# A change to a kernel

A Trainium2 kernel in raw Bass. Each change is traced through the code before it is run; then its result is given, and at the end why.

## The inputs

From the reference program:

~~~python
D_MODEL = 1024
BATCH = 1
SEQ = 256
DEPTH = 2
DEC_BATCH = 8
DEC_SEQ = 1
PAST_LEN = 1024
PAGE_SIZE = 128
BRANCH_W = D_MODEL // 2
HEAD_DIM = 64
ROPE_THETA = 500000.0
EPS = 1e-6
NEG = -1e30
FORCE = 1e9
Q_BLOCK = 128
HG_HEADS = 4
HG_K = BRANCH_W // HG_HEADS
HG_V = BRANCH_W // HG_HEADS
HG_CHUNK = 64
DSA_HEADS = BRANCH_W // HEAD_DIM
DSA_KV_HEADS = 2
IDX_HEADS = 8
IDX_DIM = 64
DSA_TOPK = 256
NSA_HEADS = BRANCH_W // HEAD_DIM
NSA_KV_HEADS = 2
CMP_BLOCK = 32
CMP_STRIDE = 16
CMP_HIDDEN = HEAD_DIM
SEL_BLOCK = 64
SEL_TOPN = 16
WINDOW = 512
DSA_KV_W = DSA_KV_HEADS * HEAD_DIM
NSA_KV_W = NSA_KV_HEADS * HEAD_DIM
IN_SPLITS = (
    HG_HEADS * HG_K, HG_HEADS * HG_K, HG_HEADS * HG_V, BRANCH_W,
    DSA_HEADS * HEAD_DIM, DSA_KV_W, DSA_KV_W, IDX_HEADS * IDX_DIM, IDX_DIM, IDX_HEADS, BRANCH_W,
    NSA_HEADS * HEAD_DIM, NSA_KV_W, NSA_KV_W, NSA_KV_W, NSA_KV_W, NSA_KV_W, NSA_KV_W, NSA_HEADS * 3, BRANCH_W,
    D_MODEL, D_MODEL, D_MODEL,
)
def setup_inputs(seed: int = 0) -> dict:
    key = jax.random.key(seed)
    ks = jax.random.split(key, 20)
    nrm = lambda k, shape, scale: scale * jax.random.normal(k, shape, jnp.float32)
    n_pages = PAST_LEN // PAGE_SIZE
    n_used = DEC_BATCH * n_pages
    n_phys = n_used + (n_used + 3) // 4
    page_table = jax.random.permutation(ks[2], n_phys)[:n_used].reshape(DEC_BATCH, n_pages).astype(jnp.int32)
    wc = min(WINDOW, PAST_LEN)
    return {
        'x_prompt': nrm(ks[0], (BATCH, SEQ, D_MODEL), 1.0),
        'x_sample': nrm(ks[1], (DEC_BATCH, DEC_SEQ, D_MODEL), 1.0),
        'cache_kv': nrm(ks[3], (DEPTH, n_phys, PAGE_SIZE, CACHE_W), 1.0),
        'page_table': page_table,
        'state_win': nrm(ks[4], (DEPTH, DEC_BATCH, wc, WIN_W), 1.0),
        'state_hgrn': nrm(ks[5], (DEPTH, DEC_BATCH, HG_HEADS, HG_K, HG_V), 0.3),
        'norm_g': 1.0 + nrm(ks[6], (DEPTH, D_MODEL), 0.02),
        'w_in': nrm(ks[7], (DEPTH, D_MODEL, IN_COLS), D_MODEL ** -0.5),
        'hgrn_lb_logits': nrm(ks[8], (DEPTH, HG_HEADS * HG_K), 0.5),
        'hgrn_onorm_g': 1.0 + nrm(ks[9], (DEPTH, HG_HEADS * HG_V), 0.02),
        'dsa_qk_norm_g': 1.0 + nrm(ks[10], (DEPTH, 2, HEAD_DIM), 0.02),
        'dsa_idx_k_norm_g': 1.0 + nrm(ks[11], (DEPTH, IDX_DIM), 0.02),
        'nsa_qk_norm_g': 1.0 + nrm(ks[12], (DEPTH, 4, HEAD_DIM), 0.02),
        'nsa_cmp_pe': nrm(ks[13], (DEPTH, 2, CMP_BLOCK, HEAD_DIM), 0.1),
        'nsa_cmp_w1': nrm(ks[14], (DEPTH, 2, CMP_BLOCK * HEAD_DIM, CMP_HIDDEN), (CMP_BLOCK * HEAD_DIM) ** -0.5),
        'nsa_cmp_b1': nrm(ks[15], (DEPTH, 2, CMP_HIDDEN), 0.01),
        'nsa_cmp_w2': nrm(ks[16], (DEPTH, 2, CMP_HIDDEN, HEAD_DIM), CMP_HIDDEN ** -0.5),
        'w_branch': nrm(ks[17], (DEPTH, 3, BRANCH_W, D_MODEL), BRANCH_W ** -0.5),
        'w_out': nrm(ks[18], (DEPTH, D_MODEL, D_MODEL), D_MODEL ** -0.5),
    }
def setup_inputs(seed=0):
    import zlib
    import numpy as np
    out = dict(_drawn_inputs(seed))
    spreads = {}
    factors = {'hgrn_onorm_g': 5.776,
     'dsa_qk_norm_g': 7.088,
     'dsa_idx_k_norm_g': 6.094,
     'nsa_qk_norm_g': 4.405,
     'nsa_cmp_pe': 5.228,
     'nsa_cmp_b1': 43.758}
    for name, (base, spread) in spreads.items():
        noise = np.random.default_rng([zlib.crc32(name.encode()), seed]).standard_normal(out[name].shape)
        drawn = base * np.exp(spread * noise) if base else spread * noise
        out[name] = jnp.asarray(drawn.astype(out[name].dtype))
    for name, factor in factors.items():
        out[name] = (out[name] * factor).astype(out[name].dtype)
    return out
~~~

## The kernel

This version passes the check below. Parts that the changes do not touch are left out, as marked.

~~~python
import numpy as np
import concourse.bass as bass
from concourse import mybir
from contextlib import ExitStack
F32 = mybir.dt.float32
I32 = mybir.dt.int32
ALU = mybir.AluOpType
ACT = mybir.ActivationFunctionType
AXX = mybir.AxisListType.X
D = 1024
LP = 256
NS = 8
LT = LP + NS
DEPTH = 2
PAST = 1024
PAGE = 128
NPG = PAST // PAGE
# ... lines 18 to 22 left out
CB, CS = 32, 16
NCP = (LP - CB) // CS + 1
NCS = (PAST - CB) // CS + 1
SB = 64
NSEL = PAST // SB + 1
# ... lines 28 to 32 left out
ROWS = NS * NH
# ... lines 34 to 41 left out
Z_IQ, Z_DQ, Z_NQ, Z_IK, Z_DK, Z_NCK, Z_NSK, Z_NWK, Z_NCV, Z_IW, Z_NBG, Z_HF, Z_HQ = (
    0, 4, 8, 12, 13, 14, 15, 16, 17, 18, 19, 20, 24)
NZ = 28
# ... lines 45 to 74 left out
GATE_JOBS = [(n, j) for n in GATES for j in range(2)]
# ... lines 76 to 115 left out
def constants():
# ... lines 117 to 151 left out
    cs, ss = np.arange(NCS) * CS, np.arange(NSEL) * SB
# ... lines 153 to 166 left out
def hybrid_step(nc, x_prompt, x_sample, cache_kv, page_table, state_win, state_hgrn, norm_g, w_in,
# ... lines 168 to 171 left out
    with ctx:
        def sb(name, shape, dt=F32):
            return ctx.enter_context(nc.sbuf_tensor(name, shape, dt))
        def sem(name):
            return ctx.enter_context(nc.semaphore(name))
# ... lines 177 to 184 left out
        Y = sb("Y", [128, 3, 4, LT])
# ... lines 186 to 196 left out
        gho = sb("gho", [128, 4])
# ... lines 198 to 204 left out
        pt = sb("pt", [1, NS * NPG], I32)
        st = sb("st", [128, 64])
        spare = sb("spare", [128, 1])
        epsb = sb("epsb", [128, 1])
# ... lines 209 to 211 left out
        def at(off, *shape, rows=128):
            n = int(np.prod(shape))
            assert off + n <= ARENA, (off, shape)
            v = arena[0:rows, off:off + n]
            if len(shape) == 2:
                v = v.rearrange("p (a b) -> p a b", a=shape[0])
            if len(shape) == 3:
                v = v.rearrange("p (a b c) -> p a b c", a=shape[0], b=shape[1])
            if len(shape) == 4:
                v = v.rearrange("p (a b c d) -> p a b c d", a=shape[0], b=shape[1], c=shape[2])
            return v
        Z = at(0, NZ, LT)
# ... lines 224 to 231 stand in the diff
        acc = at(12960, 384)
        msk = at(13728, 384)
        QI = at(13344, 4 * 80)
        iwS = at(13664, NS)[0:ROWS]
# ... lines 236 to 244 left out
        S = at(14112, NS, 4, 128)
# ... lines 246 to 249 left out
        kT = at(23360, 4, LT)
        fT = at(24416, 4, LT)
# ... lines 252 to 293 left out
        ident, head_ones, ones, rot = K("ident"), K("head_ones"), K("ones"), K("rot")
        lvl = K("levels").rearrange("p (l t) -> p l t", l=8).bitcast(I32)
        causal = K("causal")
        ps = ctx.enter_context(nc.psum_tensor("ps", [128, 8, 512], F32))
        all_steps = []
        class Steps:
            def __init__(self, name, steps, lead=0):
                self.sem, self.steps, self.done, self.lead = sem(name), list(steps), 0, lead
                self.n = len(self.steps)
                all_steps.append(self)
            def __call__(self, r, step):
                return r * self.n + (self.steps.index(step) + 1 + self.lead * self.n)
            def before(self, r, step):
                assert self.lead
                return r * self.n + (self.steps.index(step) + 1)
            def mark(self, step):
                assert self.steps[self.done % len(self.steps)] == step, (step, self.steps, self.done)
                self.done += 1
                return 1
        consts_in, x_in, pages_in, small_in = sem("consts_in"), sem("x_in"), sem("pages_in"), sem("small_in")
        w1_in = sem("w1_in")
        S_in, gsel_in, v_in = sem("S_in"), sem("gsel_in"), [sem(f"v_in{i}") for i in range(2)]
        slab_in = [sem(f"slab_in{i}") for i in range(NSLOT)]
        ik_in = [[sem(f"ik_in{u}{i}") for i in range(2)] for u in range(2)]
        page_in = [[sem(f"page_in{i}{e}") for e in range(2)] for i in range(4)]
        win_in, rows_out, hg_out, y_out, win_out = ([sem(f"win_in{i}") for i in range(2)], sem("rows_out"), sem("hg_out"), sem("y_out"),
                                                    sem("win_out"))
        init_done, windows = sem("init_done"), sem("windows")
        x_ready = sem("x_ready")
        lb_v, lb_a = sem("lb_v"), sem("lb_a")
        proj_ready, proj_free = sem("proj_ready"), sem("proj_free")
        norm_a = Steps("norm_a", ["rstd"])
        norm_v = Steps("norm_v", ["diag", "small"] + [f"hT {k}" for k in range(KD)])
        norm_p = Steps("norm_p", ["small"] + [f"xT {k}" for k in range(KD)])
        grp_a = Steps("grp_a", ["sq k", "rs k", "sq dq", "rs dq", "sq nq", "rs nq"])
        grp_p = Steps("grp_p", ["rot iq", "ss k", "rot k", "ss dq", "rot dq", "ss nq", "rot nq"])
        grp_v = Steps("grp_v", ["zr iq", "zn k", "zr k", "zn dq", "zr dq", "zn nq", "zr nq"])
        rows_p = Steps("rows_p", ["rows"])
        rows_a = Steps("rows_a", ["rows"])
        pidx_p = Steps("pidx_p", ["iw"] + [f"dot {h}" for h in range(NH)])
        pidx_a = Steps("pidx_a", ["iw"] + [f"relu {h}" for h in range(NH)])
        pidx_v = Steps("pidx_v", [f"acc {h}" for h in range(NH)] + ["mask"])
        sidx_v = Steps("sidx_v", ["qf", "iwd", "iws", "new", "left out"])
        sidx_p = Steps("sidx_p", ["iwb", "flat"])
        sidx_a = Steps("sidx_a", ["new", "relu", "flat"])
# ... lines 339 to 354 stand in the diff
        cp_a = Steps("cp_a", ["hb 0", "hb 1", "hid 0", "hid 1", "out 0", "out 1", "e", "t", "nb"])
        pg_p = Steps("pg_p", sum([[f"T {w}"] + [f"s {w - 1}"] * (w > 0) for w in range(NW)], []) + [f"s {NW - 1}"])
        pg_a = Steps("pg_a", sum([[f"K {w}"] + [f"C {w}"] * (w % NU < 4) for w in range(NW)], []))
        pg_v = Steps("pg_v", [f"C {w}" for w in range(NW) if w % NU < 4])
        GR = list(range(NS // 2))
        dc_p = Steps("dc_p", sum([[f"h {g}", f"w {g}"] for g in GR[:-1]], [])
# ... lines 361 to 374 left out
        seq_cols = slice(LP, LT)
# ... lines 376 to 445 left out
        def _(sp):
            sp.dma_start(cst[:, :], const).then_inc(consts_in, 16)
            sp.dma_start(xp[:, :, :], x_prompt[0].rearrange("(t p) d -> p t d", t=2)).then_inc(x_in, 16)
            sp.dma_start(xs[:, :], x_sample.rearrange("s o d -> s (o d)")).then_inc(x_in, 16)
            for i in range(DEPTH):
                sp.dma_start(lbl[:, i, :], hgrn_lb_logits[i].rearrange("(h k) -> k h", h=4)).then_inc(x_in, 16)
            sp.dma_start(pt[:, :], page_table.rearrange("(o a) b -> o (a b)", o=1)).then_inc(pages_in, 16)
            sp.wait_ge(pages_in, 16)
            sp.wait_ge(init_done, 2)
            for l in range(DEPTH):
                l1 = bass.ds(l, 1)
                def send(name):
                    slot = SLOT_AT[name][0]
                    at_ = STREAM.index(name)
                    if at_ >= NSLOT:
                        old = STREAM[at_ - NSLOT]
                        if old in SLAB_OF:
                            sp.wait_ge(proj_ready, l * NJOB + LAST_JOB[old])
                        else:
                            sp.wait_ge(ga_p.sem, ga_p(l, LAST_USE[old]))
                    for dst, src in slab_sources(name, l):
                        sp.dma_start(dst, src).then_inc(slab_in[slot], 16)
                sp.wait_ge(x_ready, l + 1)
                sp.dma_start(gx[:, :], norm_g[l1, :].rearrange("a (p k) -> p (a k)", k=KD)).then_inc(small_in, 16)
                sp.dma_start(gho[:, :], hgrn_onorm_g[l1, :].rearrange("a (h v) -> v (a h)", h=4)).then_inc(small_in, 16)
                sp.dma_start(gains_row[0:2, :], dsa_qk_norm_g[l1].rearrange("a g d -> (a g) d")).then_inc(small_in, 16)
                sp.dma_start(gains_row[2:3, :], dsa_idx_k_norm_g[l1]).then_inc(small_in, 16)
                sp.dma_start(gains_row[3:7, :], nsa_qk_norm_g[l1].rearrange("a g d -> (a g) d")).then_inc(small_in, 16)
                sp.dma_start(pe_row[:, :, :], nsa_cmp_pe[l1].rearrange("a k s d -> s (a k) d")).then_inc(small_in, 16)
                sp.dma_start(b1[0:HD, :], nsa_cmp_b1[l1].rearrange("a k d -> d (a k)")).then_inc(small_in, 16)
                for i, (kv, c) in enumerate(((0, 0), (0, HD), (1, 0))):
                    sp.dma_start(w2[:, i, c:c + HD], nsa_cmp_w2[l, kv]).then_inc(small_in, 16)
# ... lines 478 to 492 left out
                sp.wait_ge(sidx_p.sem, sidx_p(l, "flat"))
                for h in range(4):
                    sp.dma_start(S[:, :, h, :], state_hgrn[l1, :, h].rearrange("a s k v -> k (a s) v")).then_inc(S_in, 16)
                for name in GATES[3:] + STREAM[len(SLABS):len(SLABS) + 3]:
                    send(name)
                for kv in range(2):
# ... lines 499 to 505 stand in the diff
                for s in range(NS):
                    load_keys(sp, l, s, 0, pages)
                    sw = state_win[l1, bass.ds(s, 1), :, :].rearrange("a b (t p) c -> p (a b t) c", t=4)
                    if s >= 2:
                        sp.wait_ge(pg_p.sem, pg_p(l, f"T {(s - 2) * NU + 4}"))
                    sp.dma_start(kws[:, s % 2, :, :], sw[:, :, 0:128]).then_inc(win_in[s % 2], 16)
                    if s < 4:
                        load_values(sp, l, s, 0, pages)
                sp.wait_ge(dc_p.sem, dc_p(l, "h 3"))
# ... lines 515 to 518 left out
            sp.wait_ge(y_out, 32)
        @block.gpsimd
        def _(pool):
# ... lines 522 to 527 left out
            for l in range(DEPTH):
                l1 = bass.ds(l, 1)
# ... lines 530 to 536 left out
                for t in range(2):
                    pool.dma_start(one(p_rows[l1, 0, t * 128:t * 128 + 128, :]), row[:, t, :]).then_inc(rows_out, 16)
                    pool.dma_start(one(p_win[l1, 0, t * 128:t * 128 + 128, :]), wrow[:, t, :]).then_inc(rows_out, 16)
                pool.dma_start(one(s_rows[l1, :, 0, :]), row[0:NS, 2, :]).then_inc(rows_out, 16)
                pool.dma_start(one(s_win[l1, :, WIN - 1, :]), wrow[0:NS, 2, :]).then_inc(rows_out, 16)
                pool.dma_start(s_win[l1, :, 0:WIN - 1, :].rearrange("a s w c -> (a s) w c"),
                               state_win[l1, :, 1:WIN, :].rearrange("a s w c -> (a s) w c")).then_inc(win_out, 16)
                pool.wait_ge(hg_a.sem, hg_a(l, "sfin"))
                pool.dma_start(p_hgrn[l1, 0].rearrange("a h k v -> k (a h) v"), cb[:, :, 0:128]).then_inc(hg_out, 16)
                pool.wait_ge(hg_v.sem, hg_v(l, "sn 3"))
                pool.dma_start(s_hgrn[l1].rearrange("a s h k v -> k (a s) h v"), S[:, :, :, :]).then_inc(hg_out, 16)
                for u, h2 in enumerate(halves):
                    for kv, z in enumerate((Z_NCK, Z_NCV)):
                        for g, h in enumerate(halves):
                            nc.gpsimd.tensor_copy(XP[h2, kv, :, g * NPB:(g + 1) * NPB],
                                                  Z[h, z, 0:LP].rearrange("p (n t u) -> p t n u", t=ST, u=2)[:, :, :, u])
                        nc.gpsimd.tensor_copy(XP[h2, kv, :, 2 * NPB:], peT[h2, kv, :].rearrange("p (k t u) -> p t k u", t=ST, u=2)[:, :, :, u])
                pool.drain().then_inc(windows, 1)
                pool.wait_ge(cp_v.sem, cp_v(l, "prompt done"))
                pool.wait_ge(rows_out, l * 96 + 96)
# ... lines 557 to 560 left out
                        window_values(pool, l, s)
                pool.wait_ge(dc_p.sem, dc_p(l, "h 3"))
                for s in range(4, NS):
                    load_values(pool, l, s, 1, pages)
                    window_values(pool, l, s)
            pool.wait_ge(rows_out, DEPTH * 96)
            pool.wait_ge(win_out, DEPTH * 16)
            pool.wait_ge(hg_out, DEPTH * 32)
            pool.wait_ge(x_ready, DEPTH + 1)
            pool.dma_start(y_prompt[0].rearrange("(t p) d -> p t d", t=2), xp[:, :, :]).then_inc(y_out, 16)
            pool.dma_start(y_sample.rearrange("s o d -> s (o d)"), xs[:, :]).then_inc(y_out, 16)
            pool.wait_ge(y_out, 32)
        def is_T(job):
            return job[0] != "V"
        @block.tensor
        def _(pe):
# ... lines 577 to 580 left out
            for l in range(DEPTH):
# ... lines 582 to 622 left out
                def group(step):
                    kind, name = step.split()
                    z, n, normed, _ = GROUPS[name]
                    if kind == "ss":
                        prev = {"k": "iq", "dq": "k", "nq": "dq"}[name]
                        pe.wait_ge(grp_a.sem, grp_a(l, f"sq {name}"))
# ... lines 629 to 631 left out
                        last.then_inc(grp_p.sem, grp_p.mark(f"ss {name}"))
# ... lines 633 to 708 left out
                gates = iter(GATE_JOBS)
                Zq = Z[:, Z_HQ:Z_HQ + 4, :]
                pe.wait_ge(hg_v.sem, hg_v(l, "f"))
# ... lines 712 to 715 left out
                last.then_inc(hg_p.sem, hg_p.mark("a diag"))
                for i in range(8):
                    pe.wait_ge(hg_v.sem, hg_v(l, f"m {i}"))
                    b = 4 if i % 2 == 0 else 2
                    m = M_[:, i % 2, :].rearrange("p (h t) -> p h t", h=4)
                    if i < 7:
                        pe.wait_ge(hg_v.sem, hg_v(l, f"a {i - 2}" if i >= 2 else "a diag"))
# ... lines 723 to 729 left out
                    last.then_inc(hg_p.sem, hg_p.mark(f"a {i}"))
                    project(*next(gates))
                project(*next(gates))
                pe.wait_ge(hg_v.sem, hg_v(l, "a 6"))
                pe.wait_ge(hg_a.sem, hg_a(l, "far"))
                pe.wait_ge(proj_free, l * NJOB + JOB_AT["hi1", 0] + 4)
                for h in range(4):
                    c = slice(h * 128, h * 128 + 128)
                    mm(ps[:, 6, c], HV[:, 0, c], AT[:, 0, h, :], start=True, stop=True)
                    mm(ps[:, 7, c], HV[:, 0, c], AT[:, 2, h, :], start=True, stop=False)
                    last = mm(ps[:, 7, c], HV[:, 1, c], AT[:, 1, h, :], start=False, stop=True)
                last.then_inc(hg_p.sem, hg_p.mark("o"))
                project(*next(gates))
                pe.wait_ge(hg_v.sem, hg_v(l, "m 8"))
                kf = M_[:, 0, :].rearrange("p (h t) -> p h t", h=4)
                for t in range(2):
# ... lines 746 to 751 stand in the diff
                for h in range(4):
                    c = slice(h * 128, h * 128 + 128)
                    mm(ps[:, 4, c], kft[:, 0, c], HV[:, 0, c], start=True, stop=False)
# ... lines 755 to 778 stand in the diff
                    for j in range(4):
# ... lines 780 to 792 stand in the diff
                    x1 = SX[:, u % 2, 512:1536].rearrange("p (j s) -> p j s", j=4)
                    for j in range(4):
                        c = slice(j * 128, j * 128 + 128)
                        nc.tensor.transpose(ps[:, b, c], x0[:, j, :], ident)
                        nc.tensor.transpose(ps[:, b + 1, c], x1[:, j, 0:128], ident)
# ... lines 798 to 805 stand in the diff
                    mm(ps[:, 7, :], values(a, 1), PT[:, 2, :], start=False, stop=True).then_inc(at_p.sem, at_p.mark(f"o {u}"))
                pe.wait_ge(at_v.sem, at_v(l, "ev 5"))
                pe.wait_ge(windows, l + 1)
                pe.wait_ge(w1_in, l * 64 + 64)
                for kv in range(2):
                    for t in range(ST):
                        last = mm(ps[:, kv, 0:2 * NPB + 2], w1[:, kv, t, :], XP[:, kv, t, :], start=(t == 0), stop=(t == ST - 1))
                    last.then_inc(cp_p.sem, cp_p.mark(f"h {kv}"))
# ... lines 814 to 839 left out
                for i in range(12):
                    if i >= 4:
                        pe.wait_ge(cp_v.sem, cp_v(l, f"gb {i - 4}"))
                    mm(ps[:, i % 4, 0:LT], gsel[0:24, i, :], nbs[0:24, :], start=True, stop=True).then_inc(cp_p.sem, cp_p.mark(f"gb {i}"))
                pe.wait_ge(cp_v.sem, cp_v(l, "prompt done"))
# ... lines 845 to 858 left out
                def compress(g, part):
                    kv = part // 2
# ... lines 861 to 873 left out
                for w in range(NW):
# ... lines 875 to 889 left out
                    else:
                        pe.wait_ge(win_in[s % 2], (l * 4 + s // 2 + 1) * 16)
# ... lines 892 to 914 left out
                pe.wait_ge(dc_a.sem, dc_a(l, "scores"))
# ... lines 916 to 976 left out
                        pe.wait_ge(dc_v.sem, dc_v(l, "ev"))
# ... lines 978 to 1000 left out
        def _(act):
            A = nc.scalar.activation
            def copy(out, in_, scale=1.0):
                return A(out, in_, ACT.Copy, scale=scale)
# ... lines 1005 to 1011 left out
            for l in range(DEPTH):
# ... lines 1013 to 1024 left out
                def evacuate(name, only=None):
                    for j, job in enumerate(SLAB_OF[name][2]):
# ... lines 1027 to 1031 left out
                        if name[:2] == "hf":
                            A(fT[:, job[1] - Z_HF, :], src, ACT.Sigmoid)
                            A(kT[:, job[1] - Z_HF, :], src, ACT.Sigmoid, scale=-1.0).then_inc(proj_free, 1)
                            continue
                        if job[0] == "Y":
                            copy(Y[:, job[1] // 4, job[1] % 4, :], src).then_inc(proj_free, 1)
                            continue
                        if job[1] in SQUARES and job[0] == "T":
                            b, i, group = SQUARES[job[1]]
                            copy(Z[:, job[1], :], src)
                            A(SQ[b][:, i, :], src, ACT.Square).then_inc(proj_free, 1)
                            if job[1] == (Z_NWK if group == "k" else GROUPS[group][0] + 3):
                                act.drain().then_inc(grp_a.sem, grp_a.mark(f"sq {group}"))
                            continue
                        if job[0] == "T":
                            A(Z[0:job[3], job[1], :], src, ACT.Silu if name[:2] == "hq" else ACT.Copy).then_inc(proj_free, 1)
# ... lines 1048 to 1050 left out
                        copy(dst[:, 0:2, o:o + w], ps[:, n % 2, :].rearrange("p (t c) -> p t c", t=2)[:, :, 0:w]).then_inc(proj_free, 1)
                        act.wait_ge(proj_ready, l * NJOB + (n + 2))
                        copy(dst[0:NS, 2, o:o + w], ps[0:NS, (n + 1) % 2, 0:w]).then_inc(proj_free, 1)
                def roots(name):
                    n = GROUPS[name][1]
                    act.wait_ge(grp_p.sem, grp_p(l, f"ss {name}"))
                    A(T1[:, 0:n, :], ps[:, 2:2 + n, 0:LT], ACT.Ln, bias=epsb[:, :])
                    act.drain()
                    A(T1[:, 0:n, :], T1[:, 0:n, :], ACT.Exp, scale=-0.5).then_inc(grp_a.sem, grp_a.mark(f"rs {name}"))
# ... lines 1060 to 1077 left out
                copy(iwP, ps[:, 2, 0:2 * NH].rearrange("p (t h) -> p t h", t=2), IW_SCALE).then_inc(pidx_a.sem, pidx_a.mark("iw"))
# ... lines 1079 to 1082 left out
                for h in range(NH):
# ... lines 1084 to 1086 left out
                    A(RL[:, h % 2, :], ps[:, 4 + h % 2, 0:384], ACT.Relu).then_inc(pidx_a.sem, pidx_a.mark(f"relu {h}"))
# ... lines 1088 to 1099 left out
                act.drain().then_inc(hg_a.sem, hg_a.mark("gates"))
                evacuate("hi0")
                act.wait_ge(skey_p.sem, skey_p(l, "dot 3"))
                A(RI.rearrange("p (b c) -> p b c", b=2), ps[0:ROWS, 6:8, :], ACT.Relu).then_inc(sidx_a.sem, sidx_a.mark("relu"))
                evacuate("hi1")
                act.wait_ge(sidx_p.sem, sidx_p(l, "flat"))
                copy(work[:, 0:PAST].rearrange("p (b c) -> p b c", b=2), ps[0:NS, 2:4, :]).then_inc(sidx_a.sem, sidx_a.mark("flat"))
                gates = iter(GATE_JOBS)
                act.wait_ge(hg_v.sem, hg_v(l, "f"))
                A(D_, fT[:, :, 0:LP], ACT.Ln).then_inc(hg_a.sem, hg_a.mark("ln"))
                DE = (E_, D_)
                for i in range(9):
                    act.wait_ge(hg_v.sem, hg_v(l, f"d {i}"))
                    A(DE[i % 2], DE[i % 2], ACT.Exp).then_inc(hg_a.sem, hg_a.mark(f"e {i}"))
                    if i:
                        evacuate(*next(gates))
                act.wait_ge(hg_p.sem, hg_p(l, "a 7"))
                copy(AT[:, 2, :, :], ps[:, 6, :].rearrange("p (h t) -> p h t", h=4)).then_inc(hg_a.sem, hg_a.mark("far"))
                evacuate(*next(gates))
                act.wait_ge(hg_p.sem, hg_p(l, "o"))
                for t in range(2):
                    last = copy(HO[:, :, t * 128:t * 128 + 128], ps[:, 6 + t, :].rearrange("p (h t) -> p h t", h=4))
                last.then_inc(hg_a.sem, hg_a.mark("o"))
# ... lines 1123 to 1142 stand in the diff
                    act.wait_ge(at_v.sem, at_v(l, f"s {u}"))
                    x0 = SX[:, u % 2, 0:512].rearrange("p (j s) -> p j s", j=4)
                    x1 = SX[:, u % 2, 512:1536].rearrange("p (j s) -> p j s", j=4)
                    c = 8 * (u % 2)
                    for j in range(4):
                        A(x0[:, j, :], x0[:, j, :], ACT.Exp, bias=st[:, c + j:c + j + 1], accum_out=sa[:, c + j:c + j + 1])
# ... lines 1149 to 1163 stand in the diff
                silu_gates(slice(2, 3))
                for kv in range(2):
                    act.wait_ge(cp_v.sem, cp_v(l, f"sum {kv}"))
                    A(hidP[:, kv, :], hS[:, kv, 0:2 * NPB], ACT.Silu, bias=hbias[0:HD, kv:kv + 1]).then_inc(cp_a.sem, cp_a.mark(f"hid {kv}"))
                for kv in range(2):
                    act.wait_ge(cp_p.sem, cp_p(l, f"out {kv}"))
                    if kv == 0:
# ... lines 1171 to 1173 left out
                    last.then_inc(cp_a.sem, cp_a.mark(f"out {kv}"))
                act.wait_ge(cp_v.sem, cp_v(l, "s"))
                A(SC, SC, ACT.Exp).then_inc(cp_a.sem, cp_a.mark("e"))
                act.wait_ge(cp_p.sem, cp_p(l, "t"))
                copy(PTC[0:NCP].rearrange("p h t -> p (h t)").rearrange("p (b c) -> p b c", b=4), ps[0:NCP, 0:4, :]).then_inc(cp_a.sem, cp_a.mark("t"))
                A(nbs[0:24, :], Z[32:56, Z_IW, :], ACT.Exp, scale=-1.0).then_inc(cp_a.sem, cp_a.mark("nb"))
                def shift(g):
                    act.wait_ge(dc_p.sem, dc_p(l, f"h {g}"))
                    copy(hbd, ps[HD:128, 7, :].rearrange("p (x n) -> p x n", x=8)[:, :, 1:]).then_inc(dc_a.sem, dc_a.mark(f"hb {g}"))
                def hidden(g):
                    act.wait_ge(dc_v.sem, dc_v(l, f"sum {g}"))
# ... lines 1185 to 1187 left out
                def take_compressed(g):
                    act.wait_ge(dc_p.sem, dc_p(l, f"w {g}"))
                    copy(ckd[:, 2 * g:2 * g + 2, :].rearrange("p b n -> p (b n)"), ps[:, 7, 0:2 * NCS])
                    copy(CV[0:NCS, 2 * g:2 * g + 2, :].rearrange("p b n -> p (b n)"), ps[0:NCS, 7, 128:384]).then_inc(dc_a.sem, dc_a.mark(f"c {g}"))
                for w in range(NW):
# ... lines 1193 to 1196 left out
                    copy(KT[:, w % 2, :], ps[:, 3 + 2 * (w % 2), :]).then_inc(pg_a.sem, pg_a.mark(f"K {w}"))
# ... lines 1198 to 1212 left out
                act.drain().then_inc(dc_a.sem, dc_a.mark("scores"))
# ... lines 1214 to 1220 left out
                copy(PTc[0:NCS, :], ps[0:NCS, 4, 0:ROWS]).then_inc(dc_a.sem, dc_a.mark("t cmp"))
                act.wait_ge(dc_v.sem, dc_v(l, "masked"))
# ... lines 1223 to 1231 left out
                for a in range(3):
                    for d in range(KD):
# ... lines 1234 to 1236 left out
                        A(sig[:, d, :], ps[:, 4 + d % 2, 0:LT], ACT.Sigmoid).then_inc(ga_a.sem, ga_a.mark(f"m {a} {d}"))
        @block.vector
        def _(ve):
            TT, TS, STT, TC = nc.vector.tensor_tensor, nc.vector.tensor_scalar, nc.vector.scalar_tensor_tensor, nc.vector.tensor_copy
# ... lines 1241 to 1253 left out
            TT(lbl[:, 0:DEPTH, :], lbl[:, 0:DEPTH, :], st[:, 0:4].unsqueeze(1).to_broadcast([128, DEPTH, 4]), ALU.subtract).then_inc(lb_v, 1)
# ... lines 1255 to 1261 left out
            for l in range(DEPTH):
# ... lines 1263 to 1265 left out
                TS(T1[0:NS, 2, 0:NS], ident[0:NS, 0:NS], sa[0:NS, 2:3], None, ALU.mult).then_inc(norm_v.sem, norm_v.mark("diag"))
# ... lines 1267 to 1338 left out
                ve.wait_ge(hg_a.sem, hg_a(l, "gates"))
# ... lines 1340 to 1343 left out
                ve.drain().then_inc(hg_v.sem, hg_v.mark("f"))
                ve.wait_ge(hg_a.sem, hg_a(l, "ln"))
# ... lines 1346 to 1351 left out
                def decays(i):
# ... lines 1353 to 1382 left out
                    ve.drain().then_inc(hg_v.sem, hg_v.mark(f"d {i}"))
                def merge(i, banks, level):
                    ve.wait_ge(hg_p.sem, hg_p(l, "a diag" if i < 0 else f"a {i}"))
# ... lines 1386 to 1389 left out
                    ve.drain().then_inc(hg_v.sem, hg_v.mark("a diag" if i < 0 else f"a {i}"))
                decays(0)
                merge(-1, 2, 7)
                for i in range(9):
                    if i < 8:
                        decays(i + 1)
                    ve.wait_ge(hg_a.sem, hg_a(l, f"e {i}"))
# ... lines 1397 to 1400 left out
                        w = 1 << i
                        cut = lambda x, z: x.rearrange("p h (n z w) -> p h n z w", z=2, w=w)[:, :, :, z, :]
                        TT(cut(m, 0), cut(DE[i % 2], 0), cut(k, 0), ALU.mult)
                        TT(cut(m, 1), cut(DE[i % 2], 1), cut(q, 1), ALU.mult)
# ... lines 1405 to 1425 stand in the diff
                    ve.wait_ge(at_p.sem, at_p(l, f"s {u}"))
                    b, c = 3 * (u % 2), 8 * (u % 2)
                    m = msk if u < 2 else causal
                    x0 = SX[:, u % 2, 0:512].rearrange("p (j s) -> p j s", j=4)
                    x1 = SX[:, u % 2, 512:1536].rearrange("p (j s) -> p j s", j=4)
                    STT(x0, ps[:, b, :].rearrange("p (j s) -> p j s", j=4), SCALE, m[:, 0:128].unsqueeze(1).to_broadcast([128, 4, 128]), ALU.mult, ALU.add)
                    STT(x1, ps[:, b + 1:b + 3, :].rearrange("p c (j s) -> p (c j) s", j=2), SCALE, m[:, 128:384].unsqueeze(1).to_broadcast([128, 4, 256]), ALU.mult, ALU.add)
                    ve.drain()
                    RED(st[:, c:c + 4], x0, AXX, ALU.max, negate=True)
                    RED(st[:, c + 4:c + 8], x1, AXX, ALU.max, negate=True)
                    ve.drain().then_inc(at_v.sem, at_v.mark(f"s {u}"))
                def out_of_psum(u):
                    ve.wait_ge(at_p.sem, at_p(l, f"o {u}"))
                    r, a = halves[u % 2], u // 2
                    for t in range(2):
# ... lines 1441 to 1450 stand in the diff
                    x1 = SX[:, u % 2, 512:1536].rearrange("p (j s) -> p j s", j=4)
                    nc.vector.reciprocal(st[:, 16:24], sa[:, c:c + 8])
                    ve.drain()
# ... lines 1454 to 1462 stand in the diff
                    ve.drain()
                    TT(hbias[0:HD, kv:kv + 1], hS[:, kv, 2 * NPB:2 * NPB + 1], b1[0:HD, kv:kv + 1], ALU.add)\
                        .then_inc(cp_v.sem, cp_v.mark(f"sum {kv}"))
# ... lines 1466 to 1474 left out
                TT(scb, scb, st[:, 0:16].unsqueeze(2).to_broadcast([128, 16, NCP]), ALU.subtract).then_inc(cp_v.sem, cp_v.mark("s"))
# ... lines 1476 to 1492 left out
                ve.drain().then_inc(cp_v.sem, cp_v.mark("ev"))
# ... lines 1494 to 1505 left out
                ve.drain().then_inc(cp_v.sem, cp_v.mark("prompt done"))
# ... lines 1507 to 1515 left out
                def join(g):
                    ve.wait_ge(dc_a.sem, dc_a(l, f"hb {g}"))
                    TT(hsd, ps[0:HD, 7, :].rearrange("p (x n) -> p x n", x=8)[:, :, 0:NCS], hbd, ALU.add).then_inc(dc_v.sem, dc_v.mark(f"sum {g}"))
# ... lines 1519 to 1537 left out
                ve.wait_ge(dc_a.sem, dc_a(l, "scores"))
# ... lines 1539 to 1592 left out
                ve.drain().then_inc(dc_v.sem, dc_v.mark("masked"))
# ... lines 1594 to 1625 left out
                ve.drain().then_inc(dc_v.sem, dc_v.mark("ev"))
# ... lines 1627 to 1673 left out
~~~

## The check

Each version is built for the chip and then run in the instruction-level simulator with its race detector on. The run must end, and the outputs must be finite and agree with the reference within bounds. A version can fail by a data race, a semaphore race, a deadlock, NaN or inf, wrong values, a read of memory that it has not written, or a refusal by the build. The simulator fills memory that was never written with NaN and refuses most reads of bytes that still belong to an earlier tile.

## Change 1, to the kernel above

~~~diff
--- before.py
+++ after.py
@@ -224,8 +224,11 @@
         row = at(7392, 3, CW)
         wrow = at(9888, 3, 2 * 128)
         HK = at(12192, 512)[0:NS]
-        VD = at(12704, NS, 128)[0:NS]
-        HSQ = at(18208, 4, LT)
+        VD = tuple(at(o, NS, 128)[0:NS] for o in (12704, 18208, 19232, 12704))
+        HSQ = at(26528, 4 * LT)
+        od = at(27584, 512)[0:NS]
+        FQ = at(28096, 4, ROWS)
+        dqk = at(28352, 4, NS)[0:NS]
         HO = at(25472, 4, LT)
         HV = at(10656, 3, BW)
         RL = at(12192, 2, 384)
@@ -339,16 +342,15 @@
         skey_p = Steps("skey_p", sum([[f"T {u}"] + [f"dot {u - 1}"] * (u > 0) for u in range(4)], []) + ["dot 3"], lead=1)
         skey_a = Steps("skey_a", [f"T {u}" for u in range(4)])
         LV = list(range(9))
-        hg_a = Steps("hg_a", ["gates", "ln"] + [f"e {i}" for i in LV] + ["far", "o", "kfT", "sfin", "kd", "od", "sq", "rs"])
+        hg_a = Steps("hg_a", ["gates", "ln"] + [f"e {i}" for i in LV] + ["far", "o", "kfT", "kd", "sfin", "od", "odT", "sq", "ln ss", "rs"])
         hg_v = Steps("hg_v", ["f", "d 0", "a diag"] + sum([[f"d {i + 1}"] * (i < 8) + [f"m {i}"]
-                     + [f"a {i - 1}"] * (1 <= i <= 7) for i in LV], []) + sum([[f"vd {h}", f"sn {h}"] for h in range(4)], []) + ["done"])
-        hg_p = Steps("hg_p", ["a diag"] + [f"a {i}" for i in range(8)] + ["o", "kfT", "sfin", "kd"]
-                     + [f"kv {h}" for h in range(4)] + ["od", "ss"])
+                     + [f"a {i - 1}"] * (1 <= i <= 7) for i in LV], []) + ["fq", "vd 0", "vd 1", "dqk", "vd 2", "sn 0", "vd 3", "sn 1", "sn 2", "sn 3"])
+        hg_p = Steps("hg_p", ["a diag"] + [f"a {i}" for i in range(8)] + ["o", "kfT", "kd", "sfin", "qk", "od", "kv 0", "odT", "kv 1", "kv 2", "ss", "kv 3"])
         U = list(range(6))
-        at_p = Steps("at_p", ["s 0"] + sum([[f"s {u + 1}"] * (u < 5) + [f"t {u}", f"o {u}"] for u in U], []))
-        at_a = Steps("at_a", ["e 0"] + sum([[f"e {u + 1}"] * (u < 5) + [f"pt {u}"] for u in U], []))
-        at_v = Steps("at_v", ["s 0"] + sum([[f"s {u + 1}"] * (u < 5) + [f"n {u}"] + [f"ev {u - 1}"] * (u > 0)
-                                            for u in U], []) + ["ev 5"])
+        at_p = Steps("at_p", ["s 0", "s 1"] + sum([[f"t {u}"] + [f"s {u + 2}"] * (u < 4) + [f"o {u}"] for u in U], []))
+        at_a = Steps("at_a", ["e 0", "e 1"] + sum([[f"pt {u}"] + [f"e {u + 2}"] * (u < 4) for u in U], []))
+        at_v = Steps("at_v", ["s 0", "y0", "s 1", "n 0", "n 1"] + sum([[f"s {u + 2}"] * (u < 4) + [f"ev {u}"] + [f"n {u + 2}"] * (u < 4)
+                                                                 for u in U], []))
         cp_p = Steps("cp_p", ["h 0", "h 1", "out 0", "out 1", "s", "t", "o"] + [f"gb {i}" for i in range(12)])
         cp_v = Steps("cp_v", ["sum 0", "sum 1", "s", "n", "nb", "ev"] + [f"gb {i}" for i in range(12)]
                      + ["prompt done"])
@@ -499,7 +501,6 @@
                     for k in range(2):
                         sp.dma_start(w1[:, kv, :, k * HD:k * HD + HD],
                                      nsa_cmp_w1[l, kv].rearrange("(k t q) c -> k q t c", k=2, t=ST)[k]).then_inc(w1_in, 16)
-                sp.wait_ge(hg_p.sem, hg_p(l, "od"))
                 sp.wait_ge(hg_out, l * 32 + 32)
                 sp.dma_start(gsel[0:24], gate_rows.rearrange("r (n c) -> r n c", n=12)).then_inc(gsel_in, 16)
                 sp.wait_ge(cp_v.sem, cp_v(l, "prompt done"))
@@ -746,6 +747,9 @@
                     for h in range(4):
                         last = nc.tensor.transpose(ps[:, 2 + t, h * 128:h * 128 + 128], kf[:, h, t * 128:t * 128 + 128], ident)
                 last.then_inc(hg_p.sem, hg_p.mark("kfT"))
+                for h in range(4):
+                    last = nc.tensor.transpose(ps[0:NS, 5, h * 128:h * 128 + 128], kT[:, h, seq_cols], ident)
+                last.then_inc(hg_p.sem, hg_p.mark("kd"))
                 project(*next(gates))
                 pe.wait_ge(hg_a.sem, hg_a(l, "kfT"))
                 kft = M_[:, 1, :].rearrange("p (t c) -> p t c", t=2)
@@ -755,24 +759,38 @@
                     last = mm(ps[:, 4, c], kft[:, 1, c], HV[:, 1, c], start=False, stop=True)
                 last.then_inc(hg_p.sem, hg_p.mark("sfin"))
                 for h in range(4):
-                    last = nc.tensor.transpose(ps[0:NS, 5, h * 128:h * 128 + 128], kT[:, h, seq_cols], ident)
-                last.then_inc(hg_p.sem, hg_p.mark("kd"))
+                    last = mm(ps[0:NS, 2, h * NS:(h + 1) * NS], Zq[:, h, seq_cols], kT[:, h, seq_cols], start=True, stop=True)
+                last.then_inc(hg_p.sem, hg_p.mark("qk"))
                 project(*next(gates))
+                pe.wait_ge(S_in, l * 64 + 64)
+                pe.wait_ge(hg_v.sem, hg_v(l, "dqk"))
                 pe.wait_ge(hg_a.sem, hg_a(l, "kd"))
                 for h in range(4):
-                    pe.wait_ge(hg_v.sem, hg_v(l, f"vd {h}"))
+                    c = slice(h * 128, h * 128 + 128)
+                    for s in range(NS):
+                        mm(ps[0:NS, 5, c], FQ[:, h, s * NS:(s + 1) * NS], S[:, s, h, :], start=(s == 0), stop=False)
+                    last = mm(ps[0:NS, 5, c], dqk[:, h, :], HV[0:NS, 2, c], start=False, stop=True)
+                last.then_inc(hg_p.sem, hg_p.mark("od"))
+                def outer(h):
+                    pe.wait_ge(hg_v.sem, hg_v(l, f"vd {h}" if h < 2 else f"sn {h - 2}"))
+                    if h > 1:
+                        pe.wait_ge(hg_v.sem, hg_v(l, f"vd {h}"))
                     for i in range(2):
-                        last = mm(ps[:, 6 + i, :], HK[:, h * 128:h * 128 + 128], VD[:, 4 * i:4 * i + 4, :], start=True, stop=True)
+                        last = mm(ps[:, (2, 6)[h % 2] + i, :], HK[:, h * 128:h * 128 + 128], VD[h][:, 4 * i:4 * i + 4, :], start=True, stop=True)
                     last.then_inc(hg_p.sem, hg_p.mark(f"kv {h}"))
-                pe.wait_ge(hg_v.sem, hg_v(l, "sn 3"))
+                outer(0)
+                pe.wait_ge(hg_a.sem, hg_a(l, "od"))
                 for h in range(4):
-                    for s in range(NS):
-                        last = mm(ps[:, 2, h * NS + s:h * NS + s + 1], S[:, s, h, :], Zq[:, h, LP + s:LP + s + 1], start=True, stop=True)
-                last.then_inc(hg_p.sem, hg_p.mark("od"))
+                    last = nc.tensor.transpose(ps[:, 4, h * NS:(h + 1) * NS], od[:, h * 128:h * 128 + 128], ident[0:NS, 0:NS])
+                last.then_inc(hg_p.sem, hg_p.mark("odT"))
+                outer(1)
+                outer(2)
                 pe.wait_ge(hg_a.sem, hg_a(l, "sq"))
-                for h in range(4):
-                    last = mm(ps[:, 3 + h, 0:LT], ones, HSQ[:, h, :], start=True, stop=True)
+                pe.wait_ge(hg_v.sem, hg_v(l, "sn 2"))
+                for i in range(3):
+                    last = mm(ps[:, 3 + i, 0:352], ones, HSQ[:, i * 352:(i + 1) * 352], start=True, stop=True)
                 last.then_inc(hg_p.sem, hg_p.mark("ss"))
+                outer(3)
                 def scores(u):
                     a, zq, zk = attn[u // 2]
                     r, b = halves[u % 2], 3 * (u % 2)
@@ -780,13 +798,10 @@
                         mm(ps[:, b, j * 128:j * 128 + 128], Z[r, zq + j, 0:128], Z[r, zk, 0:128], start=True, stop=True)
                         last = mm(ps[:, b + 1 + j // 2, (j % 2) * 256:(j % 2) * 256 + 256], Z[r, zq + j, 128:256], Z[r, zk, 0:256], start=True, stop=True)
                     last.then_inc(at_p.sem, at_p.mark(f"s {u}"))
-                pe.wait_ge(hg_a.sem, hg_a(l, "rs"))
                 scores(0)
+                pe.wait_ge(hg_a.sem, hg_a(l, "ln ss"))
+                scores(1)
                 for u in range(6):
-                    if u < 5:
-                        if u >= 1:
-                            pe.wait_ge(at_a.sem, at_a(l, f"pt {u - 1}"))
-                        scores(u + 1)
                     b = 3 * (u % 2)
                     pe.wait_ge(at_v.sem, at_v(l, f"n {u}"))
                     x0 = SX[:, u % 2, 0:512].rearrange("p (j s) -> p j s", j=4)
@@ -798,8 +813,12 @@
                         last = nc.tensor.transpose(ps[:, b + 2, c], x1[:, j, 128:256], ident)
                     last.then_inc(at_p.sem, at_p.mark(f"t {u}"))
                     pe.wait_ge(at_a.sem, at_a(l, f"pt {u}"))
+                    if u < 4:
+                        scores(u + 2)
                     if u:
                         pe.wait_ge(at_v.sem, at_v(l, f"ev {u - 1}"))
+                    else:
+                        pe.wait_ge(hg_v.sem, hg_v(l, "sn 3"))
                     a = u // 2
                     mm(ps[:, 6, :], values(a, 0), PT[:, 0, :], start=True, stop=True)
                     mm(ps[:, 7, :], values(a, 0), PT[:, 1, :], start=True, stop=False)
@@ -1123,20 +1142,23 @@
                 evacuate(*next(gates))
                 act.wait_ge(hg_p.sem, hg_p(l, "kfT"))
                 copy(M_[:, 1, :].rearrange("p (b c) -> p b c", b=2), ps[:, 2:4, :]).then_inc(hg_a.sem, hg_a.mark("kfT"))
+                act.wait_ge(hg_p.sem, hg_p(l, "kd"))
+                copy(HK, ps[0:NS, 5, :]).then_inc(hg_a.sem, hg_a.mark("kd"))
                 evacuate(*next(gates))
                 act.wait_ge(hg_p.sem, hg_p(l, "sfin"))
                 copy(cb[:, :, 0:128], ps[:, 4, :].rearrange("p (h v) -> p h v", h=4)).then_inc(hg_a.sem, hg_a.mark("sfin"))
-                act.wait_ge(hg_p.sem, hg_p(l, "kd"))
-                copy(HK, ps[0:NS, 5, :]).then_inc(hg_a.sem, hg_a.mark("kd"))
                 evacuate(*next(gates))
                 act.drain()
                 silu_gates(slice(0, 2))
                 act.wait_ge(hg_p.sem, hg_p(l, "od"))
-                copy(HO[:, :, seq_cols], ps[:, 2, 0:4 * NS].rearrange("p (h s) -> p h s", h=4)).then_inc(hg_a.sem, hg_a.mark("od"))
+                copy(od, ps[0:NS, 5, :]).then_inc(hg_a.sem, hg_a.mark("od"))
+                act.wait_ge(hg_p.sem, hg_p(l, "odT"))
+                copy(HO[:, :, seq_cols], ps[:, 4, 0:4 * NS].rearrange("p (h s) -> p h s", h=4)).then_inc(hg_a.sem, hg_a.mark("odT"))
                 act.drain()
-                A(HSQ, HO, ACT.Square).then_inc(hg_a.sem, hg_a.mark("sq"))
+                A(HSQ, HO.rearrange("p h t -> p (h t)"), ACT.Square).then_inc(hg_a.sem, hg_a.mark("sq"))
                 act.wait_ge(hg_p.sem, hg_p(l, "ss"))
-                A(HSQ, ps[:, 3:7, 0:LT], ACT.Ln, scale=1.0 / 128, bias=epsb[:, :])
+                hsq = HSQ.rearrange("p (i c) -> p i c", i=3)
+                A(hsq, ps[:, 3:6, 0:352], ACT.Ln, scale=1.0 / 128, bias=epsb[:, :]).then_inc(hg_a.sem, hg_a.mark("ln ss"))
                 act.drain()
                 A(HSQ, HSQ, ACT.Exp, scale=-0.5).then_inc(hg_a.sem, hg_a.mark("rs"))
                 def exps(u):
@@ -1149,15 +1171,16 @@
                         A(x1[:, j, :], x1[:, j, :], ACT.Exp, bias=st[:, c + 4 + j:c + 5 + j], accum_out=sa[:, c + 4 + j:c + 5 + j])
                     act.drain().then_inc(at_a.sem, at_a.mark(f"e {u}"))
                 exps(0)
+                exps(1)
                 for u in range(6):
-                    if u < 5:
-                        exps(u + 1)
                     act.wait_ge(at_p.sem, at_p(l, f"t {u}"))
                     if u:
                         act.wait_ge(at_p.sem, at_p(l, f"o {u - 1}"))
                     else:
-                        act.wait_ge(hg_out, l * 32 + 32)
+                        act.wait_ge(hg_out, l * 32 + 16)
                     copy(PT, ps[:, 3 * (u % 2):3 * (u % 2) + 3, :]).then_inc(at_a.sem, at_a.mark(f"pt {u}"))
+                    if u < 4:
+                        exps(u + 2)
                 for kv in range(2):
                     act.wait_ge(cp_p.sem, cp_p(l, f"h {kv}"))
                     copy(hB[:, kv, :], ps[HD:128, kv, 0:2 * NPB + 2]).then_inc(cp_a.sem, cp_a.mark(f"hb {kv}"))
@@ -1405,21 +1428,29 @@
                     ve.drain().then_inc(hg_v.sem, hg_v.mark(f"m {i}"))
                     if 1 <= i <= 7:
                         merge(i - 1, 4 if (i - 1) % 2 == 0 else 2, i - 1)
+                fq = FQ.rearrange("p h x -> p (h x)")
+                ve.memset(fq, 0.0)
+                ve.drain()
+                TT(FQ[:, :, 0:ROWS:NS + 1], Z[:, Z_HQ:Z_HQ + 4, seq_cols], fT[:, :, seq_cols], ALU.mult).then_inc(hg_v.sem, hg_v.mark("fq"))
+                def diagonal_values(h):
+                    TT(VD[h], HV[0:NS, 2:3, h * 128:h * 128 + 128].to_broadcast([NS, NS, 128]),
+                       ident[0:NS, 0:NS].unsqueeze(2).to_broadcast([NS, NS, 128]), ALU.mult).then_inc(hg_v.sem, hg_v.mark(f"vd {h}"))
+                diagonal_values(0)
+                diagonal_values(1)
+                ve.wait_ge(hg_p.sem, hg_p(l, "qk"))
+                TT(dqk, ps[0:NS, 2, 0:4 * NS].rearrange("p (h s) -> p h s", h=4), ident[0:NS, 0:NS].unsqueeze(1).to_broadcast([NS, 4, NS]), ALU.mult)\
+                    .then_inc(hg_v.sem, hg_v.mark("dqk"))
+                diagonal_values(2)
                 ve.wait_ge(S_in, l * 64 + 64)
                 for h in range(4):
-                    TT(VD, HV[0:NS, 2:3, h * 128:h * 128 + 128].to_broadcast([NS, NS, 128]),
-                       ident[0:NS, 0:NS].unsqueeze(2).to_broadcast([NS, NS, 128]), ALU.mult).then_inc(hg_v.sem, hg_v.mark(f"vd {h}"))
                     ve.wait_ge(hg_p.sem, hg_p(l, f"kv {h}"))
+                    b = (2, 6)[h % 2]
                     for s in range(NS):
-                        STT(S[:, s, h, :], S[:, s, h, :], fT[:, h, LP + s:LP + s + 1], ps[:, 6 + s // 4, (s % 4) * 128:(s % 4) * 128 + 128],
+                        STT(S[:, s, h, :], S[:, s, h, :], fT[:, h, LP + s:LP + s + 1], ps[:, b + s // 4, (s % 4) * 128:(s % 4) * 128 + 128],
                             ALU.mult, ALU.add)
                     ve.drain().then_inc(hg_v.sem, hg_v.mark(f"sn {h}"))
-                ve.wait_ge(hg_a.sem, hg_a(l, "rs"))
-                for h in range(4):
-                    STT(HO[:, h, :], HO[:, h, :], gho[:, h:h + 1], HSQ[:, h, :], ALU.mult, ALU.mult)
-                ve.drain()
-                TT(Y[:, 0], Y[:, 0], HO, ALU.mult)
-                ve.drain().then_inc(hg_v.sem, hg_v.mark("done"))
+                    if h == 0:
+                        diagonal_values(3)
                 def masked(u):
                     if u >= 2:
                         ve.wait_ge(at_p.sem, at_p(l, f"t {u - 2}"))
@@ -1441,10 +1472,7 @@
                         o, c = ps[r, 6 + t, :].rearrange("p (j t) -> p j t", j=4), slice(t * 128, t * 128 + 128)
                         last = TT(Y[r, 1, :, c], o, Y[r, 1, :, c], ALU.mult) if a == 0 else TC(OC[r, a, :, c], o)
                     last.then_inc(at_v.sem, at_v.mark(f"ev {u}"))
-                masked(0)
-                for u in range(6):
-                    if u < 5:
-                        masked(u + 1)
+                def normalised(u):
                     ve.wait_ge(at_a.sem, at_a(l, f"e {u}"))
                     c = 8 * (u % 2)
                     x0 = SX[:, u % 2, 0:512].rearrange("p (j s) -> p j s", j=4)
@@ -1454,9 +1482,23 @@
                     TT(x0, x0, st[:, 16:20].unsqueeze(2).to_broadcast([128, 4, 128]), ALU.mult)
                     TT(x1, x1, st[:, 20:24].unsqueeze(2).to_broadcast([128, 4, 256]), ALU.mult)
                     ve.drain().then_inc(at_v.sem, at_v.mark(f"n {u}"))
-                    if u:
-                        out_of_psum(u - 1)
-                out_of_psum(5)
+                masked(0)
+                ve.wait_ge(hg_a.sem, hg_a(l, "rs"))
+                rs = HSQ.rearrange("p (h t) -> p h t", h=4)
+                for h in range(4):
+                    STT(HO[:, h, :], HO[:, h, :], gho[:, h:h + 1], rs[:, h, :], ALU.mult, ALU.mult)
+                ve.drain()
+                TT(Y[:, 0], Y[:, 0], HO, ALU.mult)
+                ve.drain().then_inc(at_v.sem, at_v.mark("y0"))
+                masked(1)
+                normalised(0)
+                normalised(1)
+                for u in range(6):
+                    if u < 4:
+                        masked(u + 2)
+                    out_of_psum(u)
+                    if u < 4:
+                        normalised(u + 2)
                 for kv in range(2):
                     ve.wait_ge(cp_a.sem, cp_a(l, f"hb {kv}"))
                     TT(hS[:, kv, 0:2 * NPB + 1], ps[0:HD, kv, 0:2 * NPB + 1], hB[:, kv, 1:2 * NPB + 2], ALU.add)
~~~

### Trace

1. Hunks in order.
   - Arena: `VD` becomes four views (12704, 18208, 19232, 12704). `HSQ` moves to 26528; `od`, `FQ` and `dqk` are new.
   - Step lists: `hg_a`, `hg_v`, `hg_p`, `at_p`, `at_a`, `at_v` are rewritten.
   - Sync queue: the wait on `hg_p "od"` goes; `hg_out` at l*32+32 stays.
   - Tensor: `kd` moves earlier; `qk`, a new `od` in bank 5, `outer(h)` in banks 2,3 or 6,7, `odT` in bank 4, `ss` in banks 3-5. The score loop is reordered.
   - Scalar: `kd`, `od`, `odT`, `ln ss`; the PT guard changes from `hg_out` l*32+32 to l*32+16; `exps` is reordered.
   - Vector: `fq`, `dqk`, an alternating bank for the state update, Y0 after `masked(0)`, `normalised` split out.

2. Arena ends. HO is 25472+1056=26528, HSQ ends at 27584, od at 28096, FQ (4*64) at 28352, dqk at 28384. These abut without overlap. HK ends at 12704 and VD[0] at 13728, where msk begins. S is 14112..18208, VD[1] ends at 19232, VD[2] at 20256. The printed views do not collide; the places of SX, PT, cb, D_, E_, M_ and XP are left out.

3. Do marks match their lists? Tensor calls run kfT, kd, sfin, qk, od, kv 0, odT, kv 1, kv 2, ss, kv 3, which is `hg_p`. Vector runs fq, vd 0, vd 1, dqk, vd 2, sn 0, vd 3, sn 1, sn 2, sn 3, equal to `hg_v`. Scalar runs kfT, kd, sfin, od, odT, sq, ln ss, rs. The attention lists: PE s 0, s 1, t 0, s 2, o 0, ..., t 5, o 5; ACT e 0, e 1, pt 0, e 2, ..., pt 5; DVE s 0, y0, s 1, n 0, n 1, s 2, ev 0, n 2, ..., ev 4, ev 5. All agree.

4. Arithmetic of `od`. `FQ[:, :, 0:ROWS:NS + 1]` selects 0,9,...,63: eight places, so slice s has only column s non-zero, q_s*f_s. Eight matmuls against old `S[:, s, h, :]` give row s, and `dqk` adds (q_s·k_s)v_s. That equals q times f*S+kv. FQ is zeroed, then drained, then filled, and PE's `dqk` wait is a later count than `fq`. Is S still old? `sn 0` waits `kv 0`, issued after `od`, and matmuls complete in order. Values are right.

5. Banks. `kd` in 5: PE had waited `a 6`. `qk` in 2: PE had waited ACT's `kfT`, which read 2 and 3. `od` in 5 waits ACT's `kd`. `outer(0)` overwrites 2, read by the dqk product, but PE already waited `dqk`. `odT` in 4 follows ACT's `od`, later than `sfin`. `outer(1)` uses 6,7 after ACT's `o`. `outer(2)` waits `sn 0`; `outer(3)` waits `sn 1`. `ss` in 3-5 waits `sn 2` and `sq`; 3*352=1056 columns, each 1408 bytes in a bank. All ordered.

6. VD reuse. VD[3] shares VD[0]'s bytes and is written after `sn 0`, hence after PE read for `kv 0`. The early VD[0] write over acc and QI lacks the S_in wait; DVE's earlier `hg_a "ln"` wait stands behind ACT's waits on skey `dot 3` and sidx `flat`. Closed for these views.

7. Scores. `scores(0)` takes 0-2: gate reads precede ACT's `sq`, and bank 2 is freed by `sn 2`. `scores(1)` takes 3-5 after `ln ss`. For u=2, `scores(2)` follows `pt 0`. `o 0` in 6,7 waits `sn 3`; `o 3` waits `ev 2`. Ordered.

8. Is there a cycle? First trip: e 0 and e 1 need s 0 and s 1; n 0 needs e 0; t 0 needs n 0; pt 0 needs t 0; s 2 (PE) needs pt 0; DVE s 2 needs t 0 and PE s 2; o 0 needs sn 3; ev 0 needs o 0; n 2 needs e 2. Middle, u=3: pt 3 needs t 3 and o 2, o 2 needs ev 1, and DVE issues ev 1 before n 3. Last: t 5 needs n 5, after ev 3; ev 5 needs o 5, which needs ev 4. No cycle.

9. Sync queue: the lost `od` wait is implied, since `hg_out` at l*32+32 requires the S store, issued after `sn 3`, itself after `od`.

10. The PT guard. The Pool queue has `pool.wait_ge(hg_a.sem, hg_a(l, "sfin"))`, a store of `cb[:, :, 0:128]` with `.then_inc(hg_out, 16)`, `pool.wait_ge(hg_v.sem, hg_v(l, "sn 3"))`, then a store of S with `.then_inc(hg_out, 16)`. No wait on `hg_out` stands between them. ACT now does `act.wait_ge(hg_out, l * 32 + 16)` before writing PT. Is 16 uniquely the cb store?

11. Count for l=0: 0, then both stores may be in flight. ACT reaches the wait after `t 0`, which needs `n 0`, which DVE issues after `sn 3`. By then Pool is allowed to issue the S store, and nothing makes it wait for ACT. Sixteen can be the cb store, or increments from both, such as 10 of cb and 6 of S. The Trainium skill's "DMA: Bandwidth & Descriptors" says the engines finish independently, and that a wait for one DMA's count on a shared semaphore can pass through the next one's completions. The same holds for l=1 at 48. Previously the wait was 32, the total of both, which had only one meaning.

12. Could same-queue issue rescue it? The same page orders nothing across the 16 engines and says one queue does not order completions. The sfin-to-sn 3 time gap makes the bad mix unlikely in time but is no order. Other multi-DMA waits printed here use totals (S_in 64, w1_in 64, rows_out 96) or per-slot semaphores, so this partial count stands alone.

13. Weighing. Values, banks, marks and cycle checks close. The remaining fault is structural and present on every schedule: a wait at a partial total with two unordered incrementing DMAs. Whether PT overlaps cb is unseen, but the semaphore ambiguity does not need that. The expected first failure is the detector's report on `hg_out`; a pass would need the detector to treat Pool's stores as completing in order.

Verdict before the run: it fails with a semaphore race (chance of passing: 17 in 100).

### Result

The version failed with a semaphore race.

~~~text
SemaphoreRace: Activation (I-8931) waits for semaphore $127 hg_out >= 16, which can be met by Pool (I-2508) (incremented it to 16) and also by Pool (I-2510) (incremented it to 32): on hardware the wait may pass after either.
~~~

## Trying a fix

Steps 10 and 11 found it: Activation's wait `hg_out >= 16` is met by I-2508, likely the `cb` store, or by I-2510, likely the `S` store. A Pool wait for the first total, before the second store, keeps the early PT guard and later totals.

~~~diff
--- before.py
+++ after.py
@@ -546,4 +546,5 @@
                 pool.dma_start(p_hgrn[l1, 0].rearrange("a h k v -> k (a h) v"), cb[:, :, 0:128]).then_inc(hg_out, 16)
                 pool.wait_ge(hg_v.sem, hg_v(l, "sn 3"))
+                pool.wait_ge(hg_out, l * 32 + 16)
                 pool.dma_start(s_hgrn[l1].rearrange("a s h k v -> k (a s) h v"), S[:, :, :, :]).then_inc(hg_out, 16)
                 for u, h2 in enumerate(halves):
~~~

Pool now issues the `S` store only after the `cb` store has given its sixteen, so its increments are ordered after those that Activation counts. In the second layer the totals are 48 and 64. No cycle arises, since the `cb` store awaits nothing behind this wait. Leaving both increments on `hg_out` keeps every unseen total valid. The remaining risk is a hidden overlap of PT, FQ or the moved VD views with left-out buffers. Chance of passing: 77 in 100.

The patched version passed the check.

The run confirms that one Pool wait makes 16 and 48 name the `cb` stores, and that no deadlock follows; the patched version was not run on a chip. The patch cures the fault and keeps the whole change. It gives up the overlap of the two stores, and holds Pool's `XP` copies behind the same wait. The message gives the stores by number only; Pool issues the `cb` store before the `S` store and the totals are 32 a layer, so the increments to 16 and to 32 in layer 0 are theirs in that order.

## Why change 1 failed

The deciding rule is in the message, and the Trainium skill's "DMA: Bandwidth & Descriptors" agrees: with two DMAs in flight on a shared semaphore, the later one's engine completions can fill the earlier one's count. Before the change, ACT's 32 needed both stores complete.

On a chip the guard can pass with part of the cb store outstanding. Harm is likely, since PT could then overwrite cb bytes still being read; the arena places of both are left out, and a bad mix needs a late cb engine (not run).

The trace in hindsight. The forecast before the first run was right. Steps 10 and 11 decided it: no wait on `hg_out` between the Pool stores, and 16 reachable by increments from both. The counts recompute: 48 for layer 1, 32 as the old total, `rows_out` 96 from six stores, and `HSQ` ending at 27584. A sentence in step 2 is false: it says that the printed views do not collide, yet `HK` (12192 to 12704) lies inside `RL` (12192 to 12960), and `VD[0]` (12704 to 13728) covers the end of `RL`, `acc`, `QI` and `iwS`. These views share bytes and must be kept apart in time, which step 6 argues for `acc` and `QI` only. The slip does not touch the verdict. The result settles step 13's doubt whether the detector would treat Pool's stores as ordered: it does not. The places of PT and cb stay open; the message needed no overlap. Since the patched version keeps the rest of the change, its pass supports steps 3 to 9, in the simulator only.

To carry over. When a DMA wait counts only some of the transfers that increment its semaphore, check that every transfer it leaves out is issued only after the wait has been met, or after the counted increments have landed; otherwise the count can be met before the transfers it stands for are complete.
